# Seven-product feed-forward of layer 1: four plain leading blocks, new chunk split, reordered and chained products, reworked norm shift

A Trainium2 kernel in Tile, reviewed for correctness before it was run.

## The reference

~~~python
import jax
import jax.numpy as jnp
from jax import lax
import numpy as np
D_MODEL = 1024
BATCH = 1
SEQ = 256
DEPTH = 2
GRID_W = 64
CTX_LEN = 256
M_HEADS = 4
M_HEAD_DIM = 256
M_WIDTH = M_HEADS * M_HEAD_DIM
M_CHUNK = 64
M_CONV = 3
A_HEADS = 8
A_NOPE = 128
A_ROPE = 64
A_VDIM = 128
A_QRANK = 384
A_KVRANK = 256
A_QBLOCK = 128
AXIS_ROT = A_ROPE // 2
ROPE_THETA = 10000.0
D_FF = 2816
N_BRANCH = 2
N_MOD = 9
EPS = 1e-6
IN_GROUPS = (('m_q', M_WIDTH), ('m_k', M_WIDTH), ('m_v', M_WIDTH), ('m_o', M_WIDTH), ('m_gate', 4 * M_HEADS), ('a_cq', A_QRANK), ('a_ckv', A_KVRANK), ('a_kr', A_ROPE), ('br_gate', N_BRANCH * D_MODEL))
IN_WIDTH = 4 * M_WIDTH + 4 * M_HEADS + A_QRANK + A_KVRANK + A_ROPE + N_BRANCH * D_MODEL
ALL_GROUPS = ('m_q', 'm_k', 'm_v', 'm_o', 'm_gate', 'a_cq', 'a_ckv', 'a_kr', 'br_gate')
CTX_KV_GROUPS = ('m_k', 'm_v', 'm_gate', 'a_ckv', 'a_kr')
kernel_name = 'hybrid_mlstm_mla_macaron_dit'
def _rmsnorm(x, g):
    xf = x.astype(jnp.float32)
    y = xf * lax.rsqrt(jnp.mean(xf * xf, axis=-1, keepdims=True) + EPS)
    return (y * g.astype(jnp.float32)).astype(x.dtype)
def _modulate(h, shift, scale):
    return h * (1 + scale) + shift
def _swiglu(h, w_up, w_dn):
    a, b = jnp.split(h @ w_up, 2, axis=-1)
    return (jax.nn.silu(a) * b) @ w_dn
def _short_conv(x, w):
    pad = M_CONV // 2
    T = x.shape[1]
    xp = jnp.pad(x, ((0, 0), (pad, pad), (0, 0)))
    return sum(xp[:, i:i + T] * w[i] for i in range(M_CONV))
def _project(h, w_in, names):
    sizes = dict(IN_GROUPS)
    offs, o = {}, 0
    for name, n in IN_GROUPS:
        offs[name] = o
        o += n
    w = w_in if names == ALL_GROUPS else jnp.concatenate([w_in[:, offs[k]:offs[k] + sizes[k]] for k in names], axis=1)
    z = h @ w
    cuts = np.cumsum([sizes[k] for k in names])[:-1].tolist()
    return dict(zip(names, jnp.split(z, cuts, axis=-1)))
def _rope_tables(row, col):
    inv = ROPE_THETA ** (-jnp.arange(0, AXIS_ROT, 2, dtype=jnp.float32) / AXIS_ROT)
    ang = jnp.concatenate([row[:, None] * inv, col[:, None] * inv], axis=-1)
    return jnp.cos(ang), jnp.sin(ang)
def _rope(x, cos, sin):
    xr = x.astype(jnp.float32).reshape(*x.shape[:-1], A_ROPE // 2, 2)
    x1, x2 = xr[..., 0], xr[..., 1]
    c, s = cos[:, None, :], sin[:, None, :]
    out = jnp.stack([x1 * c - x2 * s, x1 * s + x2 * c], axis=-1)
    return out.reshape(x.shape).astype(x.dtype)
def _mlstm_kvg(z, p):
    B, T = z['m_k'].shape[:2]
    k = jax.nn.silu(_short_conv(z['m_k'], p['w_conv'][:, M_WIDTH:])).reshape(B, T, M_HEADS, M_HEAD_DIM)
    v = z['m_v'].reshape(B, T, M_HEADS, M_HEAD_DIM)
    g = (z['m_gate'] + p['b_gate']).reshape(B, T, 2, 2, M_HEADS)
    return k, v, g
def _mlstm_q(z, p):
    B, T = z['m_q'].shape[:2]
    q = jax.nn.silu(_short_conv(z['m_q'], p['w_conv'][:, :M_WIDTH])) * (M_HEAD_DIM ** -0.5)
    return q.reshape(B, T, M_HEADS, M_HEAD_DIM)
def _mlstm_scan(k, v, ig, fg, state, q=None):
    B, T, H, dh = k.shape
    nc = T // M_CHUNK
    def chunks(a):
        a = a.astype(jnp.float32).reshape(B, nc, M_CHUNK, H, *a.shape[3:])
        return jnp.moveaxis(a, (1, 3), (0, 2))
    xs = (chunks(k), chunks(v), chunks(ig), chunks(jax.nn.log_sigmoid(fg.astype(jnp.float32))))
    if q is not None:
        xs = xs + (chunks(q),)
    tri = jnp.tril(jnp.ones((M_CHUNK, M_CHUNK), dtype=bool))
    def body(carry, xc):
        C, n, m = carry
        kc, vc, ic, lc = xc[:4]
        b = jnp.cumsum(lc, axis=-1)
        bL = b[..., -1]
        end_log = bL[..., None] - b + ic
        m_new = jnp.maximum(bL + m, jnp.max(end_log, axis=-1))
        a_state = jnp.exp(bL + m - m_new)
        w_end = jnp.exp(end_log - m_new[..., None])
        C_new = a_state[..., None, None] * C + jnp.einsum('bhs,bhsk,bhsv->bhkv', w_end, kc, vc)
        n_new = a_state[..., None] * n + jnp.einsum('bhs,bhsk->bhk', w_end, kc)
        new = (C_new, n_new, m_new)
        if q is None:
            return new, None
        qc = xc[4]
        dlog = jnp.where(tri, b[..., :, None] - b[..., None, :] + ic[..., None, :], -jnp.inf)
        inter = b + m[..., None]
        mj = jnp.maximum(inter, jnp.max(dlog, axis=-1))
        s = jnp.einsum('bhjd,bhsd->bhjs', qc, kc) * jnp.exp(dlog - mj[..., None])
        e_inter = jnp.exp(inter - mj)
        num = s @ vc + e_inter[..., None] * (qc @ C)
        den = jnp.sum(s, axis=-1) + e_inter * jnp.einsum('bhjk,bhk->bhj', qc, n)
        h = num / jnp.maximum(jnp.abs(den), jnp.exp(-mj))[..., None]
        return new, h
    state, hs = lax.scan(body, state, xs)
    if q is None:
        return state, None
    return state, jnp.moveaxis(hs, (0, 2), (1, 3)).reshape(B, T, H, dh)
def _identity(a):
    return a
def _flip(a):
    return a[:, ::-1]
def _mlstm_out(h, z, p):
    B, T = h.shape[:2]
    hn = _rmsnorm(h, p['g_mh'].reshape(M_HEADS, M_HEAD_DIM)).astype(z['m_o'].dtype).reshape(B, T, M_WIDTH)
    return jax.nn.sigmoid(z['m_o']) * hn
def _mla_kv(z, p, cos, sin):
    B, T = z['a_ckv'].shape[:2]
    kv = (_rmsnorm(z['a_ckv'], p['g_kva']) @ p['w_ukv']).reshape(B, T, A_HEADS, A_NOPE + A_VDIM)
    k_nope, v = kv[..., :A_NOPE], kv[..., A_NOPE:]
    k_rope = z['a_kr'][:, :, None, :]
    if cos is not None:
        k_rope = _rope(k_rope, cos, sin)
    k = jnp.concatenate([k_nope, jnp.broadcast_to(k_rope, (B, T, A_HEADS, A_ROPE))], axis=-1)
    return k, v
def _mla_q(z, p, cos, sin):
    B, T = z['a_cq'].shape[:2]
    q = (_rmsnorm(z['a_cq'], p['g_qa']) @ p['w_uq']).reshape(B, T, A_HEADS, A_NOPE + A_ROPE)
    q_nope, q_rope = q[..., :A_NOPE], q[..., A_NOPE:]
    if cos is not None:
        q_rope = _rope(q_rope, cos, sin)
    return jnp.concatenate([q_nope, q_rope], axis=-1)
def _attend(q, k, v):
    B, T, H, dqk = q.shape
    blk = min(A_QBLOCK, T)
    nb = T // blk
    scale = dqk ** -0.5
    qb = jnp.moveaxis(q.reshape(B, nb, blk, H, dqk), 1, 0)
    def one(qi):
        s = jnp.einsum('bqhd,bkhd->bhqk', qi, k).astype(jnp.float32) * scale
        pr = jax.nn.softmax(s, axis=-1).astype(v.dtype)
        return jnp.einsum('bhqk,bkhd->bqhd', pr, v)
    o = lax.map(one, qb)
    return jnp.moveaxis(o, 0, 1).reshape(B, T, H * v.shape[-1])
def _merge(hm, ha, z, p):
    g_m, g_a = jnp.split(jax.nn.sigmoid(z['br_gate']), N_BRANCH, axis=-1)
    return (g_m * (hm @ p['w_bm']) + g_a * (ha @ p['w_ba'])) @ p['w_out']
def _token_mix(hc, hx, p, cos, sin, ctx_out):
    zc = _project(hc, p['w_in'], ALL_GROUPS if ctx_out else CTX_KV_GROUPS)
    zx = _project(hx, p['w_in'], ALL_GROUPS)
    B = hx.shape[0]
    kc, vc, gc = _mlstm_kvg(zc, p)
    kx, vx, gx = _mlstm_kvg(zx, p)
    qc = _mlstm_q(zc, p) if ctx_out else None
    qx = _mlstm_q(zx, p)
    state0 = (jnp.zeros((B, M_HEADS, M_HEAD_DIM, M_HEAD_DIM), jnp.float32), jnp.zeros((B, M_HEADS, M_HEAD_DIM), jnp.float32), jnp.zeros((B, M_HEADS), jnp.float32))
    h_ctx, h_lat = 0.0, 0.0
    for d in range(2):
        f = _identity if d == 0 else _flip
        st_c, hcd = _mlstm_scan(f(kc), f(vc), f(gc[:, :, d, 0]), f(gc[:, :, d, 1]), state0, None if qc is None else f(qc))
        _, hxd = _mlstm_scan(f(kx), f(vx), f(gx[:, :, d, 0]), f(gx[:, :, d, 1]), st_c, f(qx))
        h_lat = h_lat + f(hxd)
        if ctx_out:
            h_ctx = h_ctx + f(hcd)
    k_c, v_c = _mla_kv(zc, p, None, None)
    k_x, v_x = _mla_kv(zx, p, cos, sin)
    a_lat = _attend(_mla_q(zx, p, cos, sin), jnp.concatenate([k_c, k_x], axis=1), jnp.concatenate([v_c, v_x], axis=1))
    y_lat = _merge(_mlstm_out(h_lat, zx, p), a_lat, zx, p)
    if not ctx_out:
        return None, y_lat
    a_ctx = _attend(_mla_q(zc, p, None, None), k_c, v_c)
    y_ctx = _merge(_mlstm_out(h_ctx, zc, p), a_ctx, zc, p)
    return y_ctx, y_lat
def setup_inputs(seed: int = 0) -> dict:
    key = jax.random.key(seed)
    ks = jax.random.split(key, 32)
    L, D = DEPTH, D_MODEL
    def nrm(k, shape, s):
        return s * jax.random.normal(k, shape, jnp.float32)
    def gain(k, shape):
        return 1.0 + 0.05 * jax.random.normal(k, shape, jnp.float32)
    ib = nrm(ks[20], (L, 2, M_HEADS), 0.1)
    fb = 3.0 + 3.0 * jax.random.uniform(ks[21], (L, 2, M_HEADS), jnp.float32)
    b_gate = jnp.stack([ib, fb], axis=2).reshape(L, 4 * M_HEADS)
    return {
        'x': nrm(ks[0], (BATCH, SEQ, D), 1.0),
        'c': nrm(ks[1], (BATCH, D), 1.0),
        'ctx': nrm(ks[2], (BATCH, CTX_LEN, D), 1.0),
        'c_ctx': nrm(ks[3], (D,), 1.0),
        'w_ada': nrm(ks[4], (L, D, N_MOD * D), 0.5 * D ** -0.5),
        'b_ada': nrm(ks[5], (L, N_MOD * D), 0.02),
        'g_n1': gain(ks[6], (L, D)),
        'g_n2': gain(ks[7], (L, D)),
        'g_n3': gain(ks[8], (L, D)),
        'w_ff1_up': nrm(ks[9], (L, D, 2 * D_FF), D ** -0.5),
        'w_ff1_dn': nrm(ks[10], (L, D_FF, D), D_FF ** -0.5),
        'w_ff2_up': nrm(ks[11], (L, D, 2 * D_FF), D ** -0.5),
        'w_ff2_dn': nrm(ks[12], (L, D_FF, D), D_FF ** -0.5),
        'w_in': nrm(ks[13], (L, D, IN_WIDTH), D ** -0.5),
        'b_gate': b_gate,
        'w_conv': nrm(ks[14], (L, M_CONV, 2 * M_WIDTH), M_CONV ** -0.5),
        'g_mh': gain(ks[15], (L, M_WIDTH)),
        'g_qa': gain(ks[16], (L, A_QRANK)),
        'g_kva': gain(ks[17], (L, A_KVRANK)),
        'w_uq': nrm(ks[18], (L, A_QRANK, A_HEADS * (A_NOPE + A_ROPE)), A_QRANK ** -0.5),
        'w_ukv': nrm(ks[19], (L, A_KVRANK, A_HEADS * (A_NOPE + A_VDIM)), A_KVRANK ** -0.5),
        'w_bm': nrm(ks[22], (L, M_WIDTH, D), M_WIDTH ** -0.5),
        'w_ba': nrm(ks[23], (L, A_HEADS * A_VDIM, D), (A_HEADS * A_VDIM) ** -0.5),
        'w_out': nrm(ks[24], (L, D, D), D ** -0.5),
        'g_final': gain(ks[25], (D,)),
    }
def reference(x, c, ctx, c_ctx, w_ada, b_ada, g_n1, g_n2, g_n3, w_ff1_up, w_ff1_dn, w_ff2_up, w_ff2_dn, w_in, b_gate, w_conv, g_mh, g_qa, g_kva, w_uq, w_ukv, w_bm, w_ba, w_out, g_final):
    S = x.shape[1]
    ROWS = S // GRID_W
    row = jnp.repeat(jnp.arange(ROWS, dtype=jnp.float32), GRID_W)
    col = jnp.tile(jnp.arange(GRID_W, dtype=jnp.float32), ROWS)
    cos, sin = _rope_tables(row, col)
    for l in range(DEPTH):
        last = l == DEPTH - 1
        p = {'w_in': w_in[l], 'b_gate': b_gate[l], 'w_conv': w_conv[l], 'g_mh': g_mh[l], 'g_qa': g_qa[l], 'g_kva': g_kva[l], 'w_uq': w_uq[l], 'w_ukv': w_ukv[l], 'w_bm': w_bm[l], 'w_ba': w_ba[l], 'w_out': w_out[l]}
        mx = [m[:, None, :] for m in jnp.split(jax.nn.silu(c) @ w_ada[l] + b_ada[l], N_MOD, axis=-1)]
        mc = jnp.split(jax.nn.silu(c_ctx) @ w_ada[l] + b_ada[l], N_MOD, axis=-1)
        x = x + 0.5 * mx[2] * _swiglu(_modulate(_rmsnorm(x, g_n1[l]), mx[0], mx[1]), w_ff1_up[l], w_ff1_dn[l])
        ctx = ctx + 0.5 * mc[2] * _swiglu(_modulate(_rmsnorm(ctx, g_n1[l]), mc[0], mc[1]), w_ff1_up[l], w_ff1_dn[l])
        y_ctx, y_lat = _token_mix(_modulate(_rmsnorm(ctx, g_n2[l]), mc[3], mc[4]), _modulate(_rmsnorm(x, g_n2[l]), mx[3], mx[4]), p, cos, sin, not last)
        x = x + mx[5] * y_lat
        x = x + 0.5 * mx[8] * _swiglu(_modulate(_rmsnorm(x, g_n3[l]), mx[6], mx[7]), w_ff2_up[l], w_ff2_dn[l])
        if not last:
            ctx = ctx + mc[5] * y_ctx
            ctx = ctx + 0.5 * mc[8] * _swiglu(_modulate(_rmsnorm(ctx, g_n3[l]), mc[6], mc[7]), w_ff2_up[l], w_ff2_dn[l])
    return _rmsnorm(x, g_final)
_drawn_inputs = setup_inputs
def setup_inputs(seed=0):
    import zlib
    import numpy as np
    out = dict(_drawn_inputs(seed))
    spreads = {}
    factors = {'g_n1': 5.148,
     'g_n2': 8.0,
     'g_n3': 5.458,
     'g_mh': 8.0,
     'g_qa': 8.0,
     'g_kva': 8.0,
     'w_uq': 2.687}
    for name, (base, spread) in spreads.items():
        noise = np.random.default_rng([zlib.crc32(name.encode()), seed]).standard_normal(out[name].shape)
        drawn = base * np.exp(spread * noise) if base else spread * noise
        out[name] = jnp.asarray(drawn.astype(out[name].dtype))
    for name, factor in factors.items():
        out[name] = (out[name] * factor).astype(out[name].dtype)
    return out
~~~

## The kernel before

This version passed the check below.

Parts that the change does not touch are left out, as marked.

~~~python
from itertools import chain, groupby
from contextlib import ExitStack, nullcontext
import numpy as np
import concourse.bass as bass
from concourse import mybir
F32 = mybir.dt.float32
F32R = mybir.dt.float32r
I32 = mybir.dt.int32
AF = mybir.ActivationFunctionType
ALU = mybir.AluOpType
AX = mybir.AxisListType
PSUM = bass.MemoryType.PSUM
P = 128
D = 1024
KB = D // P
T = 512
HALF = 256
DEPTH = 2
NH = 4
HD = 256
AH = 8
NOPE = 128
ROPE = 64
QR = 384
KVR = 256
DFF = 2816
FB = DFF // P
CH = FB // 2
NMOD = 9
EPS = 1e-6
GRID_W = 64
THETA = 10000.0
UW = 1024
CTX = slice(0, HALF)
LAT = slice(HALF, T)
MAGIC = 3072.0
RSQRT_BITS = float(0x5F3759DF)
AHEAD = 150
AHEAD_S = 110
SEVEN = ((1, 0),)
FIRST = 2
STEPS = (FB - FIRST) // 2
CHUNKS = ((2, 3), (0, 4), (0, 3))
WB = 4
STB = 6
FEED = ((2, 10.5), (5, 10))
SLOW = (3, 2)
EARLY = 2
SOON = 40
TAIL = 2
START = ((4, 4), (4, 4))
MARKS = (7, 7, 7, 7, 7, 7)
BEHIND = {5: 2, 7: 10}
PLAIN = (0, 0, 0, 1, 1, 1, 1, 0)
ROOM = (((1, 2, 2), (2, 4, 4), (3, 4, 4), (4, 4, 6), (4, 4, 8)), ((2, 4, 4), (2, 4, 8), (3, 4, 8), (4, 4, 8), (4, 4, 8)))
GATES = [32 * d + 64 * k + h for d in range(2) for k in range(2) for h in range(4)]
SEL = [0, 1, 2, 3, 32, 33, 34, 35]
def _columns():
    cols, n = {}, 0
    def add(key, width):
        nonlocal n
        cols[key] = n
        n += width
    add("g_final", 8)
    add("cond", 16)
    for l in range(DEPTH):
        for name in ("g_n1", "g_n2", "g_n3", "g_mh"):
            add((name, l), 8)
        add(("b_ada", l), 72)
        add(("w_conv", l), 48)
        add(("g_qa", l), 3)
        add(("g_kva", l), 2)
        add(("b_gate", l), 1)
    return cols, n
COLS, NCOL = _columns()
def _unit_index():
    idx, n = {}, 0
    for l in range(DEPTH):
        for ff in range(2):
            if ff == 1:
                for key in [(k, l, u) for k in ("ckv", "cq01", "cq2kr") for u in range(2)]:
                    idx[key] = n
                    n += 1
                for h in range(NH):
                    for k in ("q", "k", "v", "o"):
                        for u in range(2):
                            idx[(k, l, h, u)] = n
                            n += 1
# ... lines 89 to 101 left out
            if (l, ff) in SEVEN:
                for i in range(FIRST):
                    for u in range(2):
                        idx[("up", l, ff, i, u)] = n
                        n += 1
                for t in range(STEPS):
                    for q in ("a11", "a12", "a21", "a22"):
                        idx[("up7", l, ff, t, q)] = n
                        n += 1
                for c in range(len(CHUNKS)):
                    for nb in range(KB):
                        idx[("dn7", l, ff, c, nb)] = n
                        n += 1
                continue
            for c in range(2):
                for i in range(c * CH, (c + 1) * CH):
                    for u in range(2):
                        idx[("up", l, ff, i, u)] = n
                        n += 1
                for nb in range(KB):
# ... lines 122 to 125 left out
UNITS, NUNIT = _unit_index()
ADA = {g: 8 * i for i, g in enumerate([(0, g) for g in range(2, NMOD)] + [(1, g) for g in range(NMOD)])}
DN_SPLIT = ((0, 6), (6, CH))
def body(ctx, tc, A):
# ... lines 130 to 133 left out
    cp = ctx.enter_context(tc.tile_pool(name="const", bufs=1))
    wp = ctx.enter_context(tc.tile_pool(name="wp", bufs=3))
    ap_ = ctx.enter_context(tc.tile_pool(name="ap", bufs=54))
    sp = ctx.enter_context(tc.tile_pool(name="sp", bufs=4))
    pp = ctx.enter_context(tc.tile_pool(name="pp", bufs=8, space=PSUM))
    V, S, G, TE = nc.vector, nc.scalar, nc.gpsimd, nc.tensor
    def act(dt=F32, name="a"):
        return ap_.tile([P, 516], dt, tag="act", name=name)
    def psum(name="ps"):
        return pp.tile([P, 512], F32, tag="ps", name=name)
    hh = cp.tile([P, KB, T], F32R, name="hh")
    hl = cp.tile([P, KB, T], F32R, name="hl")
    vecs = cp.tile([P, NCOL], F32, name="vecs")
    consts = cp.tile([P, 2 * P + 2 * HALF], F32, name="consts")
# ... lines 148 to 151 left out
    dp = ctx.enter_context(tc.tile_pool(name="dram", bufs=1, space=bass.MemoryType.DRAM))
    aside = dp.tile([P, KB, T], F32, name="aside")
# ... lines 154 to 163 left out
    ones = cp.tile([P, P], F32, name="ones")
# ... lines 165 to 167 left out
    epsc = cp.tile([P, 1], F32, name="epsc")
    G.memset(epsc, EPS)
    sel_s = cp.tile([100, 8], F32, name="sel_s")
    sel = cp.tile([100, 8], F32R, name="sel")
    spread = cp.tile([P, P], F32, name="spread")
    zo = cp.tile([P, 2, 4], F32, name="zo")
    G.memset(zo, 0.0)
    G.memset(zo[:, :, 0:1], 1.0)
    gmh = cp.tile([P, DEPTH, KB], F32, name="gmh")
# ... lines 177 to 179 left out
    def vcol(key, i=0):
        c = COLS[key] + i
        return vecs[:, c : c + 1]
    def pair(n):
        if n <= HALF:
            t = act(F32R, "hl")
            return t[:, :n], t[:, HALF : HALF + n]
        return act(F32R, "hi")[:, :n], act(F32R, "lo")[:, :n]
    def split(src, n, hi_lo=None, scale=None):
        hi, lo = pair(n) if hi_lo is None else hi_lo
        if scale is None:
            S.activation(hi, src, AF.Copy)
            V.tensor_tensor(lo, src, hi.bitcast(F32), ALU.subtract)
        else:
            S.activation(hi, src, AF.Copy, scale=scale)
            V.scalar_tensor_tensor(lo, src, scale, hi.bitcast(F32), ALU.mult, ALU.subtract)
        return hi, lo
    ahead = [1]
    behind = []
    gates = []
    def load(dst, src):
        with tc.issue_after(behind.pop(0)) if behind else nullcontext():
            nc.sync.dma_start(dst, src)
    def unit(key, n, kb):
        with tc.high_priority(offset=ahead[0]):
            st = wp.tile([P, UW], F32, tag="st", name="st", bufs=STB)
            load(st[:, :n], wall[UNITS[key], :, :n])
            hi = wp.tile([P, UW], F32R, tag="wh", name="wh", bufs=WB)
            lo = wp.tile([P, UW], F32R, tag="wl", name="wl", bufs=WB)
            a, v = gates.pop(0) if gates else (None, None)
            with tc.issue_after(a) if a else nullcontext():
                S.activation(hi[:, :n], st[:, :n], AF.Copy)
            with tc.issue_after(v) if v else nullcontext():
                V.tensor_tensor(lo[:, :n], st[:, :n], hi[:, :n].bitcast(F32), ALU.subtract)
        r = "p (k n) -> p k n"
        return hi[:, :n].rearrange(r, k=kb), lo[:, :n].rearrange(r, k=kb)
    def units(keys, n, kb):
        res = []
        for key in keys:
            hi, lo = unit(key, n, kb)
            for k in range(kb):
                res.append((hi[:, k, :], lo[:, k, :]))
        return res
    def mm3(ps, lhs, rhs, lsl=slice(None), rsl=slice(None), late=False):
        n = len(lhs)
        steps = [(k, *p) for k in range(n) for p in ((0, 0), (1, 0), (0, 1))]
        if late:
            steps.sort(key=lambda t: t[2])
        for i, (k, a, b) in enumerate(steps):
            TE.matmul(ps, lhs[k][a][:, lsl], rhs[k][b][:, rsl], start=i == 0, stop=i == 3 * n - 1)
    def mmu(parts, keys, n, kb, rhs, flip=False, turns=True):
        k0, nk = 0, len(rhs)
        for key in keys:
# ... lines 233 to 263 left out
    def tanh_half(out, src):
        held[0] = "tanh"
        S.activation(out, src, AF.Tanh, scale=0.5)
    def silu2(out, src):
        tanh_half(out, src)
        V.scalar_tensor_tensor(out, out, 1.0, src, ALU.add, ALU.mult)
    mods = {}
    mhalf = cp.tile([P, 2, 72], F32, name="mhalf")
    for l in range(DEPTH):
        for s in range(2):
            mods[l, s] = cp.tile([P, 72], F32, name=f"mod{l}{s}")
# ... lines 275 to 283 left out
    def ada_first():
        scp = cp.tile([P, KB, 4], F32R, name="scp")
        sc3 = sc.rearrange("p (k s) -> p k s", s=2)
        split(sc3, 16, (scp[:, :, 0:2], scp[:, :, 2:4]))
        bias = cp.tile([P, 16], F32, name="bias")
# ... lines 289 to 347 left out
    class Ada:
# ... lines 349 to 352 left out
        def load(self, upto):
            while len(self.loaded) < min(upto, self.n):
                self.loaded.append(ada_load(*self.todo[len(self.loaded)]))
        def run(self, frac):
            if self.cb is None:
                self.cb = silu_rows()
            while self.done < min(self.n, round(frac * self.n)):
                self.load(self.done + self.ahead)
                l, g, j = self.todo[self.done]
                ada_block(self.cb, l, g, j, self.loaded[self.done])
                if j == 7:
                    ada_group_end(l, g)
                self.done += 1
            self.load(self.done + self.ahead)
    def mod(l, s, g, j):
        return mods[l, s][:, g * 8 + j : g * 8 + j + 1]
    def newton(r, ss, n, width, t=None):
# ... lines 370 to 373 left out
    def rstd_of(sq_sum, n, width):
        ps = psum("nps")
        parts = sq_sum if isinstance(sq_sum, list) else [sq_sum]
        for i, t in enumerate(parts):
            TE.matmul(ps[:, :n], ones, t, start=i == 0, stop=i + 1 == len(parts))
        r = act(F32, "rstd")[:, :n]
        ln(r, ps[:, :n], bias=epsc, scale=1.0 / width)
        S.activation(r, r, AF.Exp, scale=-0.5)
        newton(r, ps[:, :n], n, width)
        return r
    class Norm:
        def __init__(self, cols):
            self.cols, self.sums = cols, []
        def add(self, j):
            sq = act(F32, "sq")[:, :HALF]
            S.activation(sq, xs[j][:, self.cols], AF.Square)
            if not self.sums or j == KB - 1:
                self.sums.append(sq)
            else:
                V.tensor_tensor(self.sums[0], self.sums[0], sq, ALU.add)
        def rstd(self):
            return rstd_of(self.sums, HALF, D)
    def norm_apply(nm, l, s, g, r=None):
        r = nm.rstd() if r is None else r
        marks = []
        for j in range(KB):
            t = act(F32, "nt")[:, :HALF]
            mark = V.scalar_tensor_tensor(t, xs[j][:, nm.cols], mod(l, s, g + 1, j), r, ALU.mult, ALU.mult)
            hi, sh = hh[:, j, nm.cols], mod(l, s, g, j)
            mark2 = S.activation(hi, t, AF.Identity, bias=sh)
            V.scalar_tensor_tensor(hl[:, j, nm.cols], t, sh, hi.bitcast(F32), ALU.add, ALU.subtract)
            marks.append((mark2.ins, mark.ins))
        return marks
    def hpairs(cols):
        return [(hh[:, k, cols], hl[:, k, cols]) for k in range(KB)]
    pending = []
    def flush():
        while pending:
            pending.pop()()
    def residual(ps, pcols, nb, l, s, g):
        cols = (CTX, LAT)[s]
        V.scalar_tensor_tensor(xs[nb][:, cols], ps[:, pcols], mod(l, s, g, nb), xs[nb][:, cols], ALU.mult, ALU.add)
    def mm_streams(ps, lhs, rhs, ks, start, stop):
        todo = [(k, a, b, s) for k in ks for a, b in ((0, 0), (1, 0), (0, 1)) for s in (0, 1)]
        for i, (k, a, b, s) in enumerate(todo):
            TE.matmul(
                ps[:, s * HALF : (s + 1) * HALF], lhs[k][a], rhs[k][s][b],
                start=start and i == 0, stop=stop and i + 1 == len(todo), skip_group_check=True,
            )
    def last_blocks(make, rhs, streams, l, g, norms, norm, tail=2):
        n = T if len(streams) == 2 else HALF
        c0 = 0 if len(streams) == 2 else HALF
        whole = KB if norms is None else KB - tail
        if norms is not None:
            need_ln()
        split_rhs = isinstance(rhs[0], dict)
        opened = {}
        if split_rhs:
            ks = range(len(rhs))
            for nb in range(2):
                opened[nb] = psum("dn"), make(nb)
                mm_streams(*opened[nb], rhs, ks[:-2], True, False)
        for nb in range(whole):
            if nb in opened:
                ps, lhs = opened[nb]
                mm_streams(ps, lhs, rhs, ks[-2:], False, True)
            elif split_rhs:
                lhs = make(nb)
                ps = psum("dn")
                mm_streams(ps, lhs, rhs, ks, True, True)
            else:
                lhs = make(nb)
                ps = psum("dn")
                mm3(ps[:, :n], lhs, rhs)
            for s in streams:
                residual(ps, slice(s * HALF - c0, (s + 1) * HALF - c0), nb, l, s, g)
                if norms is not None:
                    norms[s].add(nb)
        lhs = [make(nb) for nb in range(whole, KB)]
        for s in reversed(streams):
            for i, nb in enumerate(range(whole, KB)):
# ... lines 455 to 457 left out
                else:
                    mm3(ps[:, :HALF], lhs[i], rhs, rsl=slice(s * HALF - c0, (s + 1) * HALF - c0))
                if s == 0 and i == 0:
                    norm(1)
                residual(ps, slice(0, HALF), nb, l, s, g)
                norms[s].add(nb)
        if norms is not None:
            s = streams[0]
            if s == 0:
                pending.append(lambda: norm(0))
            else:
                norm(1)
    def up(part, hp, up_keys, lhs, dst):
        w = part.stop - part.start
        pa, pb = psum("pa"), psum("pb")
        if lhs:
            mm3(pa[:, :w], lhs, hp, lsl=slice(0, P), late=True)
            flush()
            mm3(pb[:, :w], lhs, hp, lsl=slice(P, 2 * P), late=True)
        else:
            run(mmu([(pa[:, :w], slice(0, P), True), (pb[:, :w], slice(P, 2 * P), True)], up_keys, UW, 4, hp, turns=False))
        t = act(F32, "sg")[:, :w]
        silu2(t, pa[:, :w])
        V.scalar_tensor_tensor(t, t, 0.5, pb[:, :w], ALU.mult, ALU.mult)
        gh, gl = dst
        S.activation(gh, t, AF.Copy)
        V.tensor_tensor(gl, t, gh.bitcast(F32), ALU.subtract)
    def ff(l, f, streams, queue, after):
        g0 = 0 if f == 0 else 6
        cols = slice(0, T) if len(streams) == 2 else LAT
        n = T if len(streams) == 2 else HALF
        step = [0.0]
        def drip(w):
            step[0] += w
            if queue:
                queue.run(step[0] / (2 * CH + 0.7 * (2 * KB - 3)))
        def at(dst, part):
            return [d[:, part.start - cols.start : part.stop - cols.start] for d in dst]
        for c in range(2):
            blocks = range(c * CH, (c + 1) * CH)
            keys = {i: [("up", l, f, i, u) for u in range(2)] for i in blocks}
            gs = [pair(n) for _ in blocks]
            early = []
            if c == 0:
                for i in blocks[:2]:
                    early.append((i, units(keys[i], UW, 4)))
                    if ahead[0] > 1:
                        ahead[0] = EARLY
                for part in (LAT, CTX) if len(streams) == 2 else (LAT,):
                    for i, lhs in early:
                        up(part, hpairs(part), None, lhs, at(gs[i], part))
                drip(2.0)
            for i in blocks[len(early) :]:
                up(cols, hpairs(cols), keys[i], None, at(gs[i - c * CH], cols))
                drip(1.0)
                ahead[0] = AHEAD
            def make(nb, c=c):
                r = []
                for u, (a, b) in enumerate(DN_SPLIT):
                    r += units([("dn", l, f, c, nb, u)], (b - a) * P, b - a)
                drip(0.7)
                return r
            norms = {s: Norm((CTX, LAT)[s]) for s in streams} if c else None
            last_blocks(make, gs, streams, l, g0 + 2, norms, lambda s: after(norms[s], s))
        if queue:
            queue.run(1.0)
    hx = {}
    def shifted(nm, l, s, g):
        r = nm.rstd()
        h = {}
        for a in range(2):
            for q in range(2):
                h[a, q] = t = act(F32, "h7")[:, :T].rearrange("p (k t) -> p k t", k=2)
                j0 = 4 * a + 2 * q
                for i in range(2):
                    j = j0 + i
                    V.scalar_tensor_tensor(t[:, i], xs[j][:, nm.cols], mod(l, s, g + 1, j), r, ALU.mult, ALU.mult)
                    S.activation(t[:, i], t[:, i], AF.Identity, bias=mod(l, s, g, j))
                parts7(t, hh[:, j0 : j0 + 2, nm.cols], hl[:, j0 : j0 + 2, nm.cols])
        hx[s] = h
    def parts7(t, hi, lo):
        S.activation(hi, t, AF.Copy)
        V.tensor_tensor(lo, t, hi.bitcast(F32), ALU.subtract)
    def seven(nm, l, s, g):
        shifted(nm, l, s, g)
    def differences():
        L, C = hx.pop(1), hx.pop(0)
        for r, a, cols in ((1, 0, LAT), (2, 1, LAT), (3, 1, CTX)):
            hx["op", r] = [(hh[:, 4 * a + k, cols], hl[:, 4 * a + k, cols]) for k in range(4)]
        d = {}
        makes = (
            (5, lambda o, q: V.tensor_tensor(o, L[0, q], C[0, q], ALU.subtract)),
            (6, lambda o, q: V.scalar_tensor_tensor(o, d[5, q], -1.0, C[1, q], ALU.mult, ALU.subtract)),
            (7, lambda o, q: V.tensor_tensor(o, C[1, q], C[0, q], ALU.subtract)),
            (4, lambda o, q: V.scalar_tensor_tensor(o, d[6, q], -1.0, L[1, q], ALU.mult, ALU.subtract)),
        )
        for r, make in makes:
            if r == 4:
                yield
            hx["op", r] = []
            for q in range(2):
                d[r, q] = act(F32, "d7")[:, :T].rearrange("p (k t) -> p k t", k=2)
                make(d[r, q], q)
                if r == 4:
                    hi, lo = hh[:, 2 * q : 2 * q + 2, CTX], hl[:, 2 * q : 2 * q + 2, CTX]
                else:
                    hi, lo = (act(F32R, n)[:, :T].rearrange("p (k t) -> p k t", k=2) for n in ("dh", "dl"))
                parts7(d[r, q], hi, lo)
                hx["op", r] += [(hi[:, k], lo[:, k]) for k in range(2)]
    class Step:
        def __init__(self, l, f, t):
            self.l, self.f, self.t = l, f, t
            self.st, self.v, self.ps = {}, {}, {}
            self.dst = [None, None]
        def src(self, q):
            return wall[UNITS["up7", self.l, self.f, self.t, q]]
        def fresh(self, n, q):
            self.st[n] = wp.tile([P, UW], F32, tag="st", name="st", bufs=STB)
            nc.sync.dma_start(self.st[n], self.src(q))
            return self.st[n]
        def more(self, n, q):
            nc.gpsimd.dma_start(self.st[n], self.src(q), accum_op=ALU.add)
            return self.st[n]
        def weights(self, r):
            with tc.high_priority(offset=AHEAD_S):
                if r == 1:
                    st = self.fresh("a", "a11")
                elif r == 2:
                    st = self.fresh("b", "a12")
                elif r == 5:
                    st = self.fresh("c", "a21")
                    V.tensor_tensor(st, st, self.fresh("d", "a22"), ALU.add)
                elif r == 6:
                    st = self.more("c", "a11")
                elif r == 7:
                    st = self.more("a", "a21")
                elif r == 3:
                    st = self.more("c", "a12")
                else:
                    st = self.st["d"]
                hi = wp.tile([P, UW], F32R, tag="wh", name="wh", bufs=WB)
                lo = wp.tile([P, UW], F32R, tag="wl", name="wl", bufs=WB)
                parts7(st, hi, lo)
            w = "p (b k n) -> p b k n"
            return hi.rearrange(w, b=2, k=4), lo.rearrange(w, b=2, k=4)
        def product(self, r):
            w = self.weights(r)
            b = {1: 1, 6: 1, 7: 1, 4: 1, 2: 2, 3: 2, 5: 3}[r]
            new = r in (1, 2, 5)
            if new:
                self.ps[b] = psum(f"r{b}")
            ps = self.ps[b]
            todo = [(k, p, x, y) for k in range(4) for p in range(2) for x, y in ((0, 0), (0, 1), (1, 0))]
            for i, (k, p, x, y) in enumerate(todo):
                TE.matmul(
                    ps[:, p * HALF : (p + 1) * HALF], w[x][:, p, k], hx["op", r][k][y],
                    start=new and i == 0, stop=i + 1 == len(todo), skip_group_check=True,
                )
            self.after(r)
        def tile(self, name):
            return act(F32, name)[:, :T]
        def out(self, s, t, b):
            V.scalar_tensor_tensor(t, t, -0.5, b, ALU.mult, ALU.mult)
            hi, lo = (act(F32R, n)[:, :T] for n in ("gh", "gl"))
            parts7(t, hi, lo)
            self.dst[s] = [(hi[:, i * HALF : (i + 1) * HALF], lo[:, i * HALF : (i + 1) * HALF]) for i in range(2)]
        def after(self, r):
            v, ps = self.v, self.ps
            if r in (1, 6, 7):
                with tc.high_priority(offset=SOON):
                    v[r] = self.tile("s7")
                    S.activation(v[r], ps[1], AF.Copy)
                    if r == 6:
                        V.tensor_tensor(ps[2], ps[3], v[6], ALU.add)
            if r == 2:
                a, t = self.tile("a7"), self.tile("t7")
                with tc.high_priority(offset=SOON):
                    V.tensor_tensor(a, ps[2], v[1], ALU.add)
                silu2(t, a)
                v["lat"] = t
            elif r == 7:
                v["b"] = self.tile("b7")
                V.tensor_tensor(v["b"], ps[3], v[7], ALU.add)
            elif r == 3:
                v["ctx"] = self.tile("t7")
                silu2(v["ctx"], ps[2])
                self.out(0, v["ctx"], v["b"])
            elif r == 4:
                self.out(1, v["lat"], ps[1])
    def ff7(l, f, after):
        g0 = 0 if f == 0 else 6
        steps = [Step(l, f, t) for t in range(STEPS)]
        t0 = 0
        for c, (first, n) in enumerate(CHUNKS):
            gs = []
            if first:
                early = [(i, units([("up", l, f, i, u) for u in range(2)], UW, 4)) for i in range(first)]
                for s, part in ((1, LAT), (0, CTX)):
                    for i, lhs in early:
                        if s:
                            gs.append({})
                        hi, lo = pair(HALF)
                        up(part, hpairs(part), None, lhs, (hi, lo))
                        gs[i][s] = hi, lo
                        if s == 0:
                            if i == 0:
                                rest = differences()
                            next(rest, None)
            mine = steps[t0 : t0 + n]
            t0 += n
            for st in mine:
                st.product(1)
                st.product(2)
                if st.t == 0:
                    st.product(5)
                st.product(6)
                if st.t + 1 < STEPS:
                    steps[st.t + 1].product(5)
                st.product(7)
                st.product(3)
                st.product(4)
                gs += [{s: st.dst[s][i] for s in (0, 1)} for i in range(2)]
            def make(nb, c=c, nk=len(gs)):
                return units([("dn7", l, f, c, nb)], nk * P, nk)
            norms = {s: Norm((CTX, LAT)[s]) for s in (0, 1)} if c + 1 == len(CHUNKS) else None
            last_blocks(make, gs, [0, 1], l, g0 + 2, norms, lambda s: after(norms[s], s))
    def mix(l, after):
        last = l == DEPTH - 1
        allc = slice(0, T)
        qc = LAT if last else allc
        qn = qc.stop - qc.start
        q0 = qc.start
        hall, hq = hpairs(allc), hpairs(qc)
        two = (slice(0, P), slice(P, 2 * P))
        qstr = (1,) if last else (0, 1)
        ready = {}
        if not last:
            put_aside()
        class Feed:
            def __init__(self):
                self.items, self.chains, self.slow, self.done = [], [], [], set()
                self.pumps = 0
            def add(self, key, gen):
                self.items.append((key, gen))
            def chain(self, key, gen):
                self.chains.append((key, gen))
            def draw(self, chains, n):
                while n and chains:
                    key, gen = chains[0]
                    try:
                        next(gen)
                        n -= 1
                    except StopIteration:
                        chains.pop(0)
                        self.done.add(key)
            def pump(self, n=1):
                self.draw(self.chains, n)
                for _ in range(n):
                    self.pumps += 1
                    if self.pumps % SLOW[last] == 0:
                        self.draw(self.slow, 1)
            def advance(self, i):
                key, gen = self.items[i]
                try:
                    next(gen)
                    return True
                except StopIteration as e:
                    self.items.pop(i)
                    if e.value is None:
                        self.done.add(key)
                    else:
                        self.chain(key, e.value)
                    return False
            def step(self, n=1, open_=lambda key: True):
                while n:
                    i = next((i for i, (key, _) in enumerate(self.items) if open_(key)), None)
                    if i is None:
                        return
                    n -= self.advance(i)
            def until(self, key):
                while key not in self.done:
                    i = next((i for i, (k, _) in enumerate(self.items) if k == key), None)
                    if i is not None:
                        self.advance(i)
# ... lines 742 to 747 left out
        def banks():
            if qn == T:
                ps = [psum("p0"), psum("p1")]
                return ps, [(ps[b], two[b], True) for b in range(2)]
            ps = psum("p01")
            return [ps], [(ps[:, b * HALF : (b + 1) * HALF], two[b], b == 0) for b in range(2)]
# ... lines 754 to 757 left out
        def split_gen(jobs, scale=None):
# ... lines 759 to 761 left out
            for src, hi, lo in jobs:
                if scale is None:
                    V.tensor_tensor(lo, src, hi.bitcast(F32), ALU.subtract)
                else:
                    V.scalar_tensor_tensor(lo, src, scale, hi.bitcast(F32), ALU.mult, ALU.subtract)
                yield
        def conv_start(ps):
# ... lines 769 to 773 left out
        def conv_gen(jobs, scale):
            mid = []
            for cpd, wc, _, _ in jobs:
                mid.append(act(F32, "cv")[:, :T])
            for tap in range(3):
                for (cpd, wc, _, _), c_ in zip(jobs, mid):
                    c3 = c_.rearrange("p (s t) -> p s t", s=2)
                    segs = [slice(0, 2)] if wc[0] == wc[1] else [slice(0, 1), slice(1, 2)]
                    for s in segs:
                        w = vcol(("w_conv", l), wc[s.start] + 16 * tap)
# ... lines 784 to 797 left out
        def gate_rows():
            ps = psum("gps")
            TE.matmul(ps, spread[64:80, :], gz[64:80, :], start=True, stop=True)
            f, i_, e = act(F32, "gf"), act(F32, "gi"), act(F32, "ge")
            bg = vcol(("b_gate", l))
            V.tensor_scalar(f[0:36, :T], ps[64:100, :], bg[64:100], None, ALU.add)
            V.tensor_scalar(i_[0:36, :T], ps[0:36, :], bg[0:36], None, ALU.add)
            feed.slow.append(("gate rows", gate_chain(f, i_, e)))
        def gate_chain(f, i_, e):
            rows = lambda t, a=0, b=36: t[a:b, :T]
            yield from log_sigm(rows(f), rows(e))
            fh, ih = act(F32, "gfh"), act(F32, "gih")
            for src, hi in ((f, fh), (i_, ih)):
                V.tensor_scalar(rows(hi), rows(src), MAGIC, None, ALU.add)
                yield
                V.tensor_scalar(rows(hi), rows(hi), MAGIC, None, ALU.subtract)
                yield
                V.tensor_tensor(rows(src), rows(src), rows(hi), ALU.subtract)
                yield
            zero = act(F32, "zero")
# ... lines 818 to 820 left out
            G.memset(rows(bl), 0.0)
            def scan(dst, src0, src1, d, cols, init, op0, op1):
                a = 32 * d
                o, p, q = dst[a : a + 4, cols], src0[a : a + 4, cols], src1[a : a + 4, cols]
                if d:
                    o, p, q = o[:, ::-1], p[:, ::-1], q[:, ::-1]
                V.tensor_tensor_scan(o, p, q, init, op0, op1)
            for d in range(2):
                for cols in (CTX, LAT):
                    scan(bh, fh, zero, d, cols, 0.0, ALU.add, ALU.add)
                    yield
                    scan(bl, f, zero, d, cols, 0.0, ALU.add, ALU.add)
                    yield
            pk1, pk2, mt = act(F32, "pk1"), act(F32, "pk2"), act(F32, "mt")
            pk3 = act(F32, "pk3")
            for t in (pk1, pk2, pk3, mt):
                G.memset(t[:, :T], 0.0)
            V.tensor_tensor(rows(pk1), rows(ih), rows(bh), ALU.subtract)
            yield
            V.tensor_tensor(rows(pk1, 64, 100), rows(i_), rows(bl), ALU.subtract)
            yield
            edge = sp.tile([36, 3], F32, tag="edge", name="edge")
            G.memset(edge, 0.0)
            for d in range(2):
                a, le = 32 * d, (HALF - 1, 0)[d]
                r = slice(a, a + 4)
                scan(mt, pk1, pk1, d, CTX, 0.0, ALU.max, ALU.max)
                yield
                V.tensor_copy(edge[r, 0:1], bh[r, le : le + 1])
                V.tensor_copy(edge[r, 1:2], bl[r, le : le + 1])
                V.tensor_tensor(edge[r, 2:3], bh[r, le : le + 1], mt[r, le : le + 1], ALU.add)
                yield
                scan(mt, pk1, pk1, d, LAT, edge[r, 2:3], ALU.max, ALU.max)
                yield
            V.tensor_scalar(pk2[0:36, CTX], pk1[0:36, CTX], edge[:, 0:1], None, ALU.add)
            yield
            V.tensor_scalar(pk2[64:100, CTX], pk1[64:100, CTX], edge[:, 1:2], None, ALU.add)
            yield
            nm = act(F32R, "nm")
            V.tensor_copy(nm[:, :T], zero[:, :T])
            yield
            V.tensor_scalar(rows(nm), rows(mt), -1.0, None, ALU.mult)
            yield
            V.scalar_tensor_tensor(
                rows(nm, 64, 100), rows(mt), -1.0, rows(nm).bitcast(F32), ALU.mult, ALU.subtract
            )
            yield
# ... lines 868 to 874 left out
        def gate_cols():
            feed.until("gate rows")
            nm, pk1, pk2, pk3 = ready["gate"]
            colA = sp.tile([P, 4, 4, 4], F32, tag="colA", name="colA", bufs=1)
            colE = sp.tile([P, 2, 4, 4], F32, tag="colE", name="colE", bufs=1)
            colM = sp.tile([P, 4, 2, 4], F32, tag="colM", name="colM", bufs=1)
# ... lines 881 to 941 left out
        def head_qkv(h):
# ... lines 943 to 945 left out
            K = [(act(F32R, "kh")[:, :T], act(F32R, "kl")[:, :T]) for _ in range(2)]
# ... lines 947 to 954 left out
            Q = pairs2(his, los)
# ... lines 956 to 971 left out
            return iter(())
        def gate2(key, keys, name):
            ps, parts = banks()
            yield from mmu(parts, keys, UW, 4, hq)
# ... lines 976 to 991 left out
        class Head:
            def __init__(self, h):
                self.h, self.pm, self.e, self.pp = h, {}, {}, {}
                self.ht = [act(F32, "ht") for _ in qstr]
                self.ssq = sp.tile([P, 4], F32, tag="ssq", name="ssq")
                self.rr = sp.tile([P, 8], F32, tag="rr", name="rr")
# ... lines 998 to 1030 left out
            def scores(self, s, sbs):
                Q, K, _ = ready["qkv", self.h]
# ... lines 1033 to 1084 left out
            def scale(self):
                js = slice(q0 // P, 4)
                rs = sp.tile([P, 4], F32, tag="rs", name="rs")
                nw = sp.tile([P, 4], F32, tag="nw", name="nw")
                half_bits = sp.tile([P, 4], I32, tag="hb", name="hb")
# ... lines 1090 to 1184 left out
        def mla():
            def scores(p, hd, s):
# ... lines 1187 to 1198 left out
                for qb in range(2):
                    mx.append(sp.tile([P, 3], F32, tag="mx", name="mx", bufs=8))
# ... lines 1201 to 1334 left out
    sc = cp.tile([P, 16], F32, name="sc")
# ... lines 1336 to 1344 left out
    norm_apply(Norm(CTX), 0, 0, 0, r0[:, CTX])
    def final(nm, s):
        r = nm.rstd()
        for j in range(KB):
# ... lines 1349 to 1354 left out
    def normed(l, f, g):
        do = seven if (l, f) in SEVEN else norm_apply
        return lambda nm, s: do(nm, l, s, g)
    def half(l, f, queue, after):
        if (l, f) in SEVEN:
            ff7(l, f, after)
# ... lines 1361 to 1367 left out
def _pack(I):
# ... lines 1369 to 1451 left out
    consts = np.concatenate([eye, swap, np.tile(cos, (2, 1)), np.tile(sin, (2, 1))], 1)
# ... lines 1453 to 1459 left out
def kernel(**inputs):
# ... lines 1461 to 1465 left out
    aps = {
        k: nc.dram_tensor(k, a.shape, mybir.dt.from_np(a.dtype), kind="ExternalInput").ap()
        for k, a in arrays.items()
    }
    aps["out"] = nc.dram_tensor("out", (P, KB, HALF), F32, kind="ExternalOutput").ap()
# ... lines 1471 to 1476 left out
~~~

## The change

The Strassen–Winograd style first feed-forward of layer 1 now computes four hidden blocks the plain way and leaves nine two-block steps, in chunks of 6, 8 and 8 blocks. The extra plain blocks give the tensor engine work while the operand differences are being formed. Products are pinned to one tensor-engine order with `issue_after`, and the last two steps are interleaved so that the tail does not wait on evacuations. The norm writes the split `hh`/`hl` operands directly and shifts the full-precision copies afterwards, and the closing down-projection holds back three output blocks instead of two.

~~~diff
--- before.py
+++ after.py
@@ -37,11 +37,11 @@
 RSQRT_BITS = float(0x5F3759DF)
 AHEAD = 150
 AHEAD_S = 110
 SEVEN = ((1, 0),)
-FIRST = 2
+FIRST = 4
 STEPS = (FB - FIRST) // 2
-CHUNKS = ((2, 3), (0, 4), (0, 3))
+CHUNKS = ((4, 1), (0, 4), (0, 4))
 WB = 4
 STB = 6
 FEED = ((2, 10.5), (5, 10))
 SLOW = (3, 2)
@@ -531,10 +531,14 @@
                 j0 = 4 * a + 2 * q
                 for i in range(2):
                     j = j0 + i
                     V.scalar_tensor_tensor(t[:, i], xs[j][:, nm.cols], mod(l, s, g + 1, j), r, ALU.mult, ALU.mult)
-                    S.activation(t[:, i], t[:, i], AF.Identity, bias=mod(l, s, g, j))
-                parts7(t, hh[:, j0 : j0 + 2, nm.cols], hl[:, j0 : j0 + 2, nm.cols])
+                    hi, sh = hh[:, j, nm.cols], mod(l, s, g, j)
+                    S.activation(hi, t[:, i], AF.Identity, bias=sh)
+                    V.scalar_tensor_tensor(hl[:, j, nm.cols], t[:, i], sh, hi.bitcast(F32), ALU.add, ALU.subtract)
+        for (a, q), t in h.items():
+            for i in range(2):
+                S.activation(t[:, i], t[:, i], AF.Identity, bias=mod(l, s, g, 4 * a + 2 * q + i))
         hx[s] = h
     def parts7(t, hi, lo):
         S.activation(hi, t, AF.Copy)
         V.tensor_tensor(lo, t, hi.bitcast(F32), ALU.subtract)
@@ -599,22 +603,24 @@
                 lo = wp.tile([P, UW], F32R, tag="wl", name="wl", bufs=WB)
                 parts7(st, hi, lo)
             w = "p (b k n) -> p b k n"
             return hi.rearrange(w, b=2, k=4), lo.rearrange(w, b=2, k=4)
-        def product(self, r):
+        def product(self, r, mark):
             w = self.weights(r)
             b = {1: 1, 6: 1, 7: 1, 4: 1, 2: 2, 3: 2, 5: 3}[r]
             new = r in (1, 2, 5)
             if new:
-                self.ps[b] = psum(f"r{b}")
+                self.ps[b] = psum("r" + "ABC"[b - 1])
             ps = self.ps[b]
             todo = [(k, p, x, y) for k in range(4) for p in range(2) for x, y in ((0, 0), (0, 1), (1, 0))]
             for i, (k, p, x, y) in enumerate(todo):
-                TE.matmul(
-                    ps[:, p * HALF : (p + 1) * HALF], w[x][:, p, k], hx["op", r][k][y],
-                    start=new and i == 0, stop=i + 1 == len(todo), skip_group_check=True,
-                )
+                with tc.issue_after(mark) if mark and i == 0 else nullcontext():
+                    mm = TE.matmul(
+                        ps[:, p * HALF : (p + 1) * HALF], w[x][:, p, k], hx["op", r][k][y],
+                        start=new and i == 0, stop=i + 1 == len(todo), skip_group_check=True,
+                    )
             self.after(r)
+            return mm.ins
         def tile(self, name):
             return act(F32, name)[:, :T]
         def out(self, s, t, b):
             V.scalar_tensor_tensor(t, t, -0.5, b, ALU.mult, ALU.mult)
@@ -624,18 +630,20 @@
         def after(self, r):
             v, ps = self.v, self.ps
             if r in (1, 6, 7):
                 with tc.high_priority(offset=SOON):
-                    v[r] = self.tile("s7")
+                    v[r] = self.tile("s" + "abc"[(1, 6, 7).index(r)])
                     S.activation(v[r], ps[1], AF.Copy)
-                    if r == 6:
-                        V.tensor_tensor(ps[2], ps[3], v[6], ALU.add)
             if r == 2:
-                a, t = self.tile("a7"), self.tile("t7")
+                v[2] = self.tile("a7")
                 with tc.high_priority(offset=SOON):
-                    V.tensor_tensor(a, ps[2], v[1], ALU.add)
-                silu2(t, a)
-                v["lat"] = t
+                    V.tensor_tensor(v[2], ps[2], v[1], ALU.add)
+            if r in (2, 6) and 2 in v and 6 in v:
+                with tc.high_priority(offset=SOON):
+                    V.tensor_tensor(ps[2], ps[3], v[6], ALU.add)
+            if r == 2:
+                v["lat"] = self.tile("t7")
+                silu2(v["lat"], v[2])
             elif r == 7:
                 v["b"] = self.tile("b7")
                 V.tensor_tensor(v["b"], ps[3], v[7], ALU.add)
             elif r == 3:
@@ -646,13 +654,14 @@
                 self.out(1, v["lat"], ps[1])
     def ff7(l, f, after):
         g0 = 0 if f == 0 else 6
         steps = [Step(l, f, t) for t in range(STEPS)]
-        t0 = 0
+        t0, mark = 0, None
         for c, (first, n) in enumerate(CHUNKS):
             gs = []
             if first:
-                early = [(i, units([("up", l, f, i, u) for u in range(2)], UW, 4)) for i in range(first)]
+                keys = [[("up", l, f, i, u) for u in range(2)] for i in range(first)]
+                early = [(i, units(keys[i], UW, 4)) for i in range(2)]
                 for s, part in ((1, LAT), (0, CTX)):
                     for i, lhs in early:
                         if s:
                             gs.append({})
@@ -662,26 +671,30 @@
                         if s == 0:
                             if i == 0:
                                 rest = differences()
                             next(rest, None)
+                for i in range(2, first):
+                    gs.append(pair(T))
+                    up(slice(0, T), hpairs(slice(0, T)), keys[i], None, gs[i])
+                gs[2:] = [{s: [x[:, (CTX, LAT)[s]] for x in g] for s in (0, 1)} for g in gs[2:]]
             mine = steps[t0 : t0 + n]
             t0 += n
             for st in mine:
-                st.product(1)
-                st.product(2)
-                if st.t == 0:
-                    st.product(5)
-                st.product(6)
-                if st.t + 1 < STEPS:
-                    steps[st.t + 1].product(5)
-                st.product(7)
-                st.product(3)
-                st.product(4)
+                t = st.t
+                order = [(t, 1), (t, 2), (t, 6), (t + 1, 5), (t, 7), (t, 3), (t, 4)]
+                if t == 0:
+                    order.insert(0, (t, 5))
+                if t == STEPS - 2:
+                    order.insert(6, (t + 1, 1))
+                if t == STEPS - 1:
+                    order = [(t, 6), (t, 2), (t, 7), (t, 3), (t, 4)]
+                for u, r in order:
+                    mark = steps[u].product(r, mark)
                 gs += [{s: st.dst[s][i] for s in (0, 1)} for i in range(2)]
             def make(nb, c=c, nk=len(gs)):
                 return units([("dn7", l, f, c, nb)], nk * P, nk)
             norms = {s: Norm((CTX, LAT)[s]) for s in (0, 1)} if c + 1 == len(CHUNKS) else None
-            last_blocks(make, gs, [0, 1], l, g0 + 2, norms, lambda s: after(norms[s], s))
+            last_blocks(make, gs, [0, 1], l, g0 + 2, norms, lambda s: after(norms[s], s), 3)
     def mix(l, after):
         last = l == DEPTH - 1
         allc = slice(0, T)
         qc = LAT if last else allc
~~~

## The check

The check is the build for the chip, then a run in the instruction-level simulator with its race detector on. The run must end, and the outputs must be finite and agree with the reference within bounds. The ways it can end:

A. it passes
B. a data race: two accesses to the same memory (SBUF, PSUM or DRAM) that nothing orders, a PSUM bank conflict among them
C. a semaphore race: a wait that different increments can meet, or an increment or clear that is not ordered with a wait and can change what the wait sees
D. deadlock or hang: instructions wait on each other for ever, whether the build finds the cycle, the simulator stops, or the run times out
E. NaN or inf turns up in an output or on the way
F. wrong values: finite, but they differ from the reference by more than the check allows
G. a read of memory that was never written or still holds another tile's data, or an access out of bounds
H. the build refuses the kernel: no space, an operand or instruction that the hardware rules do not allow, or a check of the builder such as low-precision accumulation
I. the chip stops the program with an error

## The review, before the run

**Least trusted: what `hh`/`hl` hold when plain blocks 2 and 3 read them.**

`differences()` is a generator that pauses once, at `if r == 4: yield`. In `ff7` it is advanced inside the `early` loop for `s == 0`. At `i == 0` it is created and builds operands 5, 6 and 7. At `i == 1`, `next(rest, None)` resumes it and builds operand 4.

Operand 4 gets no tile of its own. It is written to `hh[:, 2 * q : 2 * q + 2, CTX], hl[:, 2 * q : 2 * q + 2, CTX]` for q = 0, 1, which is k = 0..3 of the context half.

Reusing that storage is sound only after the last plain reader of context k = 0..3. Operands 1, 2 and 3 use (a=0, LAT), (a=1, LAT) and (a=1, CTX), so no product needs it. In the old code the last plain reader was the CTX `up` of block 1, just before the second `next`.

The new loop `for i in range(2, first)` stands after that loop. It calls `up(slice(0, T), hpairs(slice(0, T)), keys[i], None, gs[i])`, and `hpairs` hands out `hh[:, k, cols]` for all eight k over columns 0..511. For k = 0..3, columns 0..255 now hold operand 4, a combination of latent and context activations.

Tile orders this read after that write, because that is the program order. There is no race, only the wrong operand.

Damage: blocks 2 and 3 of 22 hidden blocks, for all 256 context tokens, with half of the 1024-long contraction wrong. Both `pa` and `pb` are affected, so the SwiGLU values are unrelated to the right ones. The latent columns stay right.

Reach: the down-projection adds this to the context residual. Layer 1's mix then takes the mLSTM start state and half of the attention keys and values from context. With `g_n1` scaled by about 5, a rough estimate is a tenth or more of the context residual, far above the error of the three-term F32R products. Everything stays finite.

**Other places checked**

- Block counts: 4 + 2·9 = 22; the chunks hold 6, 8 and 8 blocks. A `dn7` unit is at most 8·128 = 1024 = `UW`.
- `shifted`: `hi` is t+sh and `hl` is (t+sh)−hi, both from the unshifted t. The in-place shift follows and is tracked. Safe.
- `gs[2:]` becomes per-stream `[hi, lo]` slices, as `rhs[k][s][b]` expects. Safe.
- Product order: at t = 7 the list is 1, 2, 6, (8,5), 7, 3, (8,1), 4. At t = 8 it is 6, 2, 7, 3, 4. Each product runs once and `steps[9]` is never reached.
- `after`: in step 8, product 6 precedes 2. The guard `2 in v and 6 in v` delays `ps[2] = ps[3] + v[6]` until `v[2]` has read `ps[2]`. Safe.
- PSUM: product 2's start clears the bank's bits and its matmuls set them on all 512 columns. Product 3 therefore adds onto the vector-written sum, as the Trainium skill's page "PSUM — Partial Sum Buffer" describes for set bits.
- PSUM slots: step 7 holds three banks and step 8 holds two at (8,1), so five of eight.
- `st` slots: at (t+1,5) the live tiles are a, b, c, d of step t and c, d of t+1, six of `STB = 6`, and b frees after its split. At (8,1), a(7) and c(7) have already had their last reader in code order. No cycle.
- `wh`/`wl`: four early units fill `WB = 4` and end before block 2's units. A tail of three holds three.
- - `act`: the eight `xs` tiles, twelve held difference tiles, sixteen `gs` tiles and about seven to fourteen step temporaries fit in 54.
- `issue_after(mark)` always points to an earlier tensor instruction, so it adds no backward edge.
- Accumulating DMAs into `st` are ordered by Tile against the split that reads the same tile.

**Chances:** A 4%, B 1%, C 1%, D 3%, E 1%, F 87%, G 1%, H 2%, I 0%.

Forecast: F.

## The result

The version gave wrong values.

~~~text
output 0 (1, 256, 1024): relative error 2.360e-01 (under 2e-2 is asked for); farthest at (0, 165, 322): 2.521193742752075 for -0.4205269515514374
~~~

## The repair

A later version passed the same check. Against the failing version:

~~~diff
--- before.py
+++ after.py
@@ -662,25 +662,25 @@
                 keys = [[("up", l, f, i, u) for u in range(2)] for i in range(first)]
                 early = [(i, units(keys[i], UW, 4)) for i in range(2)]
                 for s, part in ((1, LAT), (0, CTX)):
                     for i, lhs in early:
                         if s:
                             gs.append({})
                         hi, lo = pair(HALF)
                         up(part, hpairs(part), None, lhs, (hi, lo))
                         gs[i][s] = hi, lo
-                        if s == 0:
-                            if i == 0:
-                                rest = differences()
-                            next(rest, None)
+                        if s == 0 and i == 1:
+                            rest = differences()
+                            next(rest)
                 for i in range(2, first):
                     gs.append(pair(T))
                     up(slice(0, T), hpairs(slice(0, T)), keys[i], None, gs[i])
+                next(rest, None)
                 gs[2:] = [{s: [x[:, (CTX, LAT)[s]] for x in g] for s in (0, 1)} for g in gs[2:]]
             mine = steps[t0 : t0 + n]
             t0 += n
             for st in mine:
                 t = st.t
                 order = [(t, 1), (t, 2), (t, 6), (t + 1, 5), (t, 7), (t, 3), (t, 4)]
                 if t == 0:
                     order.insert(0, (t, 5))
                 if t == STEPS - 2:
~~~

## Which parts matter

Each of these was run through the same check:

- only the part of the repair at lines 678 to 678 (from `gs[2:] = [{s: [x[:, (CTX, LAT)[s]] for x in g] for s in (0, 1)} for g `) of the failing version: gave wrong values, as before

## Why

**The fault.** `differences()` runs in two stages, split by `if r == 4: yield`. Stage one builds operands 5, 6 and 7 in tiles of their own. Stage two builds operand 4 and splits it straight into `hh[:, 2 * q : 2 * q + 2, CTX], hl[:, 2 * q : 2 * q + 2, CTX]` for q = 0 and 1. That is blocks k = 0 to 3 of the context half of the normalised input.

The storage can be reused only once no plain block will read it again. Operands 1, 2 and 3 use (a=0, LAT), (a=1, LAT) and (a=1, CTX), so the products themselves do not need it. Before the change there were two plain blocks. The second `next(rest, None)` came right after the context `up` of block 1, their last reader.

**Order in the changed `ff7`, chunk 0.**

1. Latent `up` of blocks 0 and 1.
2. Context `up` of block 0, then `rest = differences()` and `next(rest, None)`, which is stage one.
3. Context `up` of block 1, then `next(rest, None)`, which is stage two and overwrites k = 0 to 3 of `CTX`.
4. `for i in range(2, first):` runs `up(slice(0, T), hpairs(slice(0, T)), keys[i], None, gs[i])` for blocks 2 and 3, over all eight k and all 512 columns.

In step 4 the context columns of k = 0 to 3 hold operand 4. Write L0, L1, C0, C1 for the two halves of the latent and context operands. Then d5 = L0 − C0, d6 = −d5 − C1 and d4 = −d6 − L1. Blocks 2 and 3 therefore read L0 − C0 + C1 − L1 where C0 should be, in half of the 1024-long contraction. Tile keeps the read after the write because that is code order, so nothing races and every byte is defined.

**How it reaches the output.** The wrong SwiGLU values of 2 of the 22 hidden blocks, for all 256 context tokens, enter the context residual through the first down-projection chunk. `SEVEN = ((1, 0),)` puts this in the last layer, whose mix takes its mLSTM start state and part of its attention keys and values from the context. Only latent rows are returned, so the 2.360e-01 error arrived through that mix. No run shown breaks the figure down further.

**The repair.** Two changes work together. Inside the early loop the generator is now advanced once, at `if s == 0 and i == 1:`, which runs stage one only. A new `next(rest, None)` after the loop over blocks 2 and 3 runs stage two, after the last plain reader. This is a cure: operand 4 is written only when its storage is dead.

The run of parts fits. With only the added `next(rest, None)`, the early loop still advances the generator twice. The third call finds it exhausted and does nothing, so the values stayed wrong.

The early-loop change alone was not run. By the code, stage two would then never execute and `hx["op", 4]` would be missing when `product(4)` asks for it.

Starting stage one at i = 1 instead of i = 0 looks like a matter of schedule, since stage one writes no part of `hh` or `hl`. Keeping it at i = 0 and moving only the second advance should also do; not run.

The rest of the change (the reworked `shifted`, the `issue_after` marks, the new product order, the guard in `after`, the tail of 3) is untouched by the repair, and the repaired version passed with it.

## On a chip

A chip should go wrong in the same way: the context reads of blocks 2 and 3 are ordered after the overwrite, as in the code, and they read well-defined bytes that hold another operand. This rests on the code and the simulator's result; no run on a chip is shown.

## The review in hindsight

The review was right in letter and cause. The deciding step was to ask where operand 4 is stored and who reads that storage last: "Operand 4 gets no tile of its own", then "The new loop `for i in range(2, first)` stands after that loop." Tracing the generator call by call showed that the second `next` falls before blocks 2 and 3.

It also separated ordering from meaning ("There is no race, only the wrong operand"), which ruled out the race and stale-read letters. It followed the error through the context residual into the mix, the only way it can reach the returned latent rows. The other places it called safe are lines that the repair left alone, and that version passed. There is no real flaw to name.

## What to carry to other kernels

When a change adds readers of a buffer, look for every place that reuses the buffer as scratch and check that the new readers come before the reuse in code order. Between accesses to the same memory, Tile's automatic ordering preserves the order the code states, so a read placed after a deliberate overwrite is no race, and here it showed up as wrong values. With a generator that is advanced by hand, count each `next` against its `yield` points: here an added call at the right place changed nothing, because the earlier calls had already used the generator up.
